# A change to a kernel

A Trainium2 kernel in raw Bass. Each change is traced through the code before it is run; then its result is given, and at the end why.

## The inputs

From the reference program:

~~~python
D_MODEL = 1024
BATCH = 1
SEQ = 256
DEPTH = 2
MIX_WIDTH = D_MODEL
RWKV_WIDTH = MIX_WIDTH // 2
HEAD_SIZE = 64
RWKV_HEADS = RWKV_WIDTH // HEAD_SIZE
DECAY_LORA = 64
AAA_LORA = 64
MV_LORA = 32
GATE_LORA = 128
RWKV_COLS = 3 * RWKV_WIDTH + DECAY_LORA + AAA_LORA + GATE_LORA
POOL_WIDTH = MIX_WIDTH - RWKV_WIDTH
POOL_WINDOWS = (2, 4, 8, 16)
POOL_GROUP = POOL_WIDTH // len(POOL_WINDOWS)
IN_COLS = RWKV_COLS + POOL_WIDTH
GN_EPS = 64e-5
NORM_EPS = 1e-6
N_KEYS = 128
N_EXPERTS = N_KEYS * N_KEYS
PEER_HEADS = 8
PEER_QDIM = 256
PEER_HALF = PEER_QDIM // 2
PEER_TOPK = 16
TOK_BLOCK = 128
N_A_LAYERS = DEPTH // 2
N_B_LAYERS = DEPTH - N_A_LAYERS
D_RNN = D_MODEL
LRU_HEADS = 4
LRU_BLOCK = D_RNN // LRU_HEADS
CONV_WIDTH = 4
LRU_C = 8.0
MLA_HEADS = 16
QK_NOPE = 64
QK_ROPE = 32
V_HEAD = 64
Q_LORA = 384
KV_LORA = 256
ROPE_THETA = 10000.0
Q_BLOCK = 128
ATTN_SCALE = 1.0 / math.sqrt(QK_NOPE + QK_ROPE)
N_EXPERTS_2 = N_KEYS * N_KEYS
PEER_HALF_2 = PEER_QDIM // 2
def setup_inputs(seed=0):
    out = dict(first_inputs(seed))
    for name, value in second_inputs(seed + 1).items():
        if name != "x":
            out[name + "_2"] = value
    return out
def setup_inputs(seed=0):
    import zlib
    import numpy as np
    out = dict(_drawn_inputs(seed))
    spreads = {}
    factors = {'ln1_g': 4.77,
     'w_up': 5.05,
     'a0': 3.014,
     'a_up': 3.254,
     'vres_down': 5.455,
     'vres_mu': 6.845,
     'vres_v0': 5.183,
     'vres_up': 5.301,
     'k_k': 43.416,
     'k_a': 4.692,
     'r_k': 3.383,
     'lnx_g': 23.485,
     'lnx_b': 21.514,
     'pool_scale': 5.471,
     'ln2_g': 3.833,
     'lnf_g': 3.636,
     'norm_mix_g_2': 2.712,
     'norm_ffn_g_2': 3.09,
     'lru_ba_2': 8.0,
     'lru_bx_2': 5.598,
     'kv_ada_b_2': 5.929,
     'kv_norm_g_2': 8.0,
     'mla_kv_latent_g_2': 7.328,
     'mla_q_latent_g_2': 8.0,
     'final_g_2': 7.761}
    for name, (base, spread) in spreads.items():
        noise = np.random.default_rng([zlib.crc32(name.encode()), seed]).standard_normal(out[name].shape)
        drawn = base * np.exp(spread * noise) if base else spread * noise
        out[name] = __import__('jax').numpy.asarray(drawn.astype(out[name].dtype))
    for name, factor in factors.items():
        out[name] = (out[name] * factor).astype(out[name].dtype)
    return out
~~~

## The kernel

This version passes the check below. Parts that the changes do not touch are left out, as marked.

~~~python
from contextlib import ExitStack, contextmanager
import numpy as np
import concourse.bass as bass
from concourse import mybir
F32 = mybir.dt.float32
F32R = mybir.dt.float32r
U32 = mybir.dt.uint32
I32 = mybir.dt.int32
ALU = mybir.AluOpType
ACT = mybir.ActivationFunctionType
AX = mybir.AxisListType
P = 128
T = 256
D = 1024
DC = D // P
TT = T // P
# ... lines 17 to 20 left out
HEADS = 8
TOPK = 16
KEYS = 128
EXPERTS = KEYS * KEYS
GN_EPS = 64e-5
EPS = 1e-6
# ... lines 27 to 32 left out
RAW = 4
# ... lines 34 to 54 left out
_cols("cq_g", 3)
_cols("freq", 1)
# ... lines 57 to 95 stand in the diff
              "Z0", "X1", "XT1", "Z1", "X2", "XT2", "Gm", "Z2", "X3", "XT3", "Z3", "X4", "XT4", "Z4", "XT5",
              "XA", "U0", "RpT", "Q", "W", "Y"):
    PRODUCTS += [(_name, 0), (_name, 1)]
BY_ACT = ("At", "Bt", "Kt", "Vt", "Gm", "XA", "U0")
NTH = {p: n for n, p in enumerate(PRODUCTS)}
# ... lines 101 to 112 left out
    turns = (count - k) // 4
# ... lines 114 to 121 left out
class Seen:
    def __init__(self, eng, chain):
        self.eng, self.chain_sem, self.base, self.here = eng, chain, {}, None
    def __call__(self, sem, k=1):
# ... lines 126 to 128 left out
        else:
            i, per, got = self.here
            got[sem.name] = got.get(sem.name, 0) + k
            at = self.base.get(sem.name, 0) + got[sem.name]
            self.eng.wait_ge(sem, at if i is None else i * per[sem.name] + at)
# ... lines 134 to 138 left out
    def link(self, ins, sem=None):
        sem = sem or self.chain_sem
        ins.then_inc(sem, 1)
        self(sem)
    @contextmanager
    def loop(self, turns, per):
        per = {s.name: k for s, k in per.items()}
        with self.eng.Fori(0, turns) as i:
            self.here = (i, per, {})
            yield i
            got = self.here[2]
        assert got == per, (got, per)
        self.here = None
        for s, k in per.items():
            self.base[s] = self.base.get(s, 0) + turns * k
def build(nc, x_in_dram, w_tiles, u_tiles, v_tiles, params, consts, lora, lru_w, mla_w, mla_uv, keys_t, pool_inv,
          positions, out):
    with ExitStack() as ctx:
        def sb(name, shape, dt=F32):
            return ctx.enter_context(nc.sbuf_tensor(name, shape, dt))
        def sem(name):
            return ctx.enter_context(nc.semaphore(name))
        arena = sb("arena", [P, KEYS * T])
        raw = sb("raw", [P, RAW, D])
        t_hi = sb("t_hi", [P, SPL, D], F32R)
# ... lines 164 to 168 left out
        cst = sb("cst", [P, 4, P])
        mods = sb("mods", [P, 2, 48])
# ... lines 171 to 177 stand in the diff
        ident, ones, head_ones, iota = (cst[:, k, :] for k in range(4))
        def pcol(name):
            a, n = PCOLS[name]
            return par[:, a:a + n]
        def carve(spec):
            at, got = 0, {}
            for name, shape in spec:
                size = int(np.prod(shape))
                v = arena[:, at:at + size]
                if len(shape) > 1:
                    names = " ".join(f"a{k}" for k in range(len(shape)))
                    v = v.rearrange(f"p ({names}) -> p {names}", **{f"a{k}": s for k, s in enumerate(shape)})
                got[name] = v
# ... lines 191 to 197 stand in the diff
                    ("a", quad), ("gate", quad), ("K", quad), ("R", quad), ("bonus", quad), ("y", quad),
                    ("lora", (20, P)), ("masks", (NCONST, CH)), ("pa", (4, T + 16)), ("pb", (4, T + 16)),
                    ("inv", quad)])
        wide = carve([("w", (DC, T))])["w"]
# ... lines 202 to 217 left out
        def ml_at(name):
            return {"uq": DC * T + 7 * T}[name]
        choice = [("s2", (P,)), ("cand", (HEADS, 256)), ("c2", (256,)), ("eq", (HEADS // 2, TOPK, TOPK)),
# ... lines 221 to 227 stand in the diff
                    ("sc", (TT, 16, P)), *choice])
        sum_sb = carve([("w", (DC, T)), ("keys", (16, P)), ("sum", (TT, D))])["sum"]
        oh1 = sb("oh1", [P, 2, 4, P])
# ... lines 231 to 236 stand in the diff
                     "Gm", "XA", "U0", "RpT", "Q"):
# ... lines 238 to 242 left out
        for k, c in enumerate(pair_at):
            c.update(A=chunks_of(rk["A"], k), B=chunks_of(rk["B"], k), K=chunks_of(rk["K"], k),
                     R=chunks_of(rk["R"], k), V=chunks_of(rk["rw"][:, 8:12, :], k))
        wa_hi, wa_lo = h_hi, h_lo
        def pair_bank(bank):
            return ps[:, bank, :].rearrange("p (j g k) -> p j g k", j=2, g=G4)
        loaded = [sem(f"loaded{k}") for k in range(RAW)]
        hi_done = sem("hi_done")
        lo_done = sem("lo_done")
        tile_used = sem("tile_used")
        taken = sem("taken")
        par_in = sem("par_in")
# ... lines 255 to 261 stand in the diff
        squares = sem("squares")
        sumsq = sem("sumsq")
        ms_ready = sem("ms_ready")
        root = sem("root")
        normed = sem("normed")
        h_up = sem("h_up")
        h_split = sem("h_split")
# ... lines 269 to 312 left out
        chosen = sem("chosen")
# ... lines 314 to 316 left out
        hot = sem("hot")
        gates_t = sem("gates_t")
        gated = sem("gated")
        wah = sem("wah")
# ... lines 321 to 327 left out
        def _(sp):
# ... lines 329 to 344 stand in the diff
                    elif source == "u":
                        src = u_tiles[bass.ds(s0 * KEYS + k, 1)].rearrange("a p n -> p (a n)")
                    else:
                        src = v_tiles[s0, :, bass.ds(k, 1), :].rearrange("p a n -> p (a n)")
                    sp.dma_start(raw[:, slot, :], src).then_inc(loaded[slot], 16)
# ... lines 350 to 353 left out
            sp.wait_ge(fin, 1)
            sp.dma_start(out, wide).then_inc(out_done, 16)
            sp.wait_ge(out_done, 16)
        @block.gpsimd
        def _(pool):
            seen = Seen(pool, chains["pool"])
            def pooling(l):
                pool.wait_ge(small_in, SMALL[f"mix{l}"])
# ... lines 362 to 366 left out
                bufs = [pa, pb]
                for k, win in enumerate(WINDOWS):
                    src, dst, back = bufs[k % 2], bufs[(k + 1) % 2], win // 2
                    seen.link(pool.tensor_tensor(dst[:, k:, 16:], src[:, k:, 16:], src[:, k:, 16 - back:16 + T - back],
                                                 ALU.add))
                    seen.link(pool.tensor_tensor(dst[:, k, 16:], dst[:, k, 16:], rk["inv"][:, k, :], ALU.mult))
                    last = pool.tensor_tensor(dst[:, k, 16:], dst[:, k, 16:], z[:, 14 + k, 1:], ALU.subtract)
# ... lines 374 to 379 stand in the diff
                if l < 2:
                    pool.dma_start(rk["lora"], lora[l]).then_inc(small_in, 16)
                    for h in (0, CH):
# ... lines 383 to 388 stand in the diff
                else:
                    a = ml_at("uq")
                    pool.dma_start(arena[:, a:a + 64 * P].rearrange("p (m k) -> p m k", k=P), mla_w).then_inc(small_in, 16)
                    pool.dma_start(ml["uv"], mla_uv).then_inc(small_in, 16)
                    pool.dma_start(ml["posi"].bitcast(I32), positions[0:1, :].broadcast_to([P, T])).then_inc(small_in, 16)
                    for tt in range(TT):
                        pool.dma_start(ml["posqi"][:, tt:tt + 1].bitcast(I32),
# ... lines 396 to 406 stand in the diff
                act.copy(t_hi[:, j % SPL, :], raw[:, j % RAW, :]).then_inc(hi_done, 1)
            def uppers(name):
                tiles_in_loops(act, *SEGS[name][:2], lambda n, j, k, i: upper(n, j, i, name))
            def project(name, take_out):
                first, count = SEGS[name][:2]
                upper(first, first, None, name)
                upper(first + 1, first + 1, None, name)
                def step(n, j, k, i):
                    upper(n, j, i, name)
                    take_out(k, j % 2).then_inc(taken, 1)
                tiles_in_loops(act, first + 2, count - 2, step)
                for k in (count - 2, count - 1):
                    act.wait_ge(tile_used, first + k + 1)
# ... lines 420 to 435 stand in the diff
            def modulate(shift):
                seen(normed)
                for c in range(DC):
                    ins = act.activation(wide[:, c, :], wide[:, c, :], ACT.Identity, bias=shift[:, c:c + 1],
                                         scale=gain[:, c:c + 1])
                seen.link(ins)
                ins = act.copy(h_hi[:, :, :], wide)
                ins.then_inc(h_up, 1)
            def split_upper(ready, k=1):
                seen(ready, k)
                act.copy(h_hi[:, :, :], wide).then_inc(h_up, 1)
            def rwkv(l):
                rw = rk["rw"]
                project(f"in{l}", lambda k, b: act.copy(rk["z"][:, at(k), 1:], ps[:, b:b + 1, 0:T]))
                seen(shifted)
                act.activation(rw[0:64, 12, :], rw[0:64, 12, :], ACT.Tanh).then_inc(lora_in, 1)
                act.activation(rw[:, 13, :], rw[:, 13, :], ACT.Sigmoid).then_inc(lora_in, 1)
                seen(lora_mm)
                for g in range(G4):
                    lo, hi = ps[:, 2 + g // 2, (g % 2) * T:(g % 2 + 1) * T], ps[:, 4 + g // 2, (g % 2) * T:(g % 2 + 1) * T]
                    d = act.activation(rk["dec"][:, g, :], lo, ACT.Sigmoid, bias=pcol(f"w0{l}")[:, g:g + 1])
                    act.activation(rk["a"][:, g, :], hi, ACT.Sigmoid, bias=pcol(f"a0{l}")[:, g:g + 1])
                for g in range(G4):
                    ins = act.copy(rk["gate"][:, g, :], ps[:, 6 + g // 2, (g % 2) * T:(g % 2 + 1) * T])
                if l:
                    for g in range(G4):
                        ins = act.activation(rk["tmp"][:, g, :], ps[:, g // 2, (g % 2) * T:(g % 2 + 1) * T], ACT.Sigmoid,
                                             bias=pcol("vres_v0")[:, g:g + 1])
                seen.link(ins)
                act.activation(rk["dec"], rk["dec"], ACT.Exp, scale=-DECAY).then_inc(lora_out, 1)
                seen(hsum)
                act.activation(rk["tmp"].rearrange("p (b g) t -> p b (g t)", b=2), ps[:, 2:4, :], ACT.Sqrt)\
                    .then_inc(hroot, 1)
                chunks(l)
                seen(hsum_in, 4)
                act.activation(rk["tmp"], rk["tmp"], ACT.Sqrt).then_inc(hroot, 1)
                seen(hsum, 3)
                split_upper(mix_ready)
            def chunks(l):
                def out_of(name, k):
                    act.wait_ge(pe_blk, l * PAIR_STEPS + NTH[name, k] + 1)
                    act.copy(pair_at[k][name], pair_bank(NTH[name, k] % 8)).then_inc(blk_copied, 1)
# ... lines 478 to 480 left out
            def lru():
# ... lines 482 to 485 left out
                act.activation(lr["sp"][:, 1, :], lr["sp"][:, 1, :], ACT.Ln, bias=ones[:, 0:1]).then_inc(sp_b, 1)
# ... lines 487 to 499 left out
            def attention():
# ... lines 501 to 507 left out
                for _ in range(2):
                    seen(ms_ready)
                    act.activation(ml["rinv"], ml["rinv"], ACT.Sqrt).then_inc(root, 1)
# ... lines 511 to 527 left out
            def peer(l):
                project(f"q{l}", lambda k, b: act.copy(tk["q"][:, at(k), :], ps[:, b:b + 1, 0:T]))
                for tt in range(TT):
                    for b in range(4):
                        seen(score_mm)
                        act.copy(tk["sc"][:, tt, 4 * b:4 * b + 4, :].rearrange("p a k -> p (a k)"),
# ... lines 534 to 544 stand in the diff
                for tt in range(TT):
                    b = STEPS * tt + SOFT + 3
                    in_loops(act, name, a, b, step)
                    a = b
                    seen(sm_in)
                    act.activation(tk["e"][:, 2], tk["e"][:, 2], ACT.Exp).then_inc(sm_exp, 1)
                in_loops(act, name, a, SC_SLOT + 2, step)
                seen(ranked)
                in_loops(act, name, SC_SLOT + 2, TK_SLOT + 2, step)
                act.wait_ge(sel_ready, TT * (l + 1))
# ... lines 555 to 578 stand in the diff
                    attention()
# ... lines 580 to 591 left out
        def _(dve):
            seen = Seen(dve, chains["dve"])
# ... lines 594 to 600 stand in the diff
                tiles_in_loops(dve, *SEGS[name][:2], lambda n, j, k, i: lower(n, j, name))
            def at(k):
                return bass.ds(k, 1) if not isinstance(k, int) else slice(k, k + 1)
            def add_products(name, gate):
                first, count = SEGS[name][:2]
                lower(first, first, name)
                lower(first + 1, first + 1, name)
                def take_out(k, b):
                    return stt(x[:, k, :], ps[:, b, 0:T], gate[:, k:k + 1], x[:, k, :], ALU.mult, ALU.add)
                for k in range(2, count):
                    lower(first + k, first + k, name)
                    take_out(k - 2, (first + k) % 2).then_inc(taken, 1)
                for k in (count - 2, count - 1):
                    dve.wait_ge(tile_used, first + k + 1)
# ... lines 615 to 624 stand in the diff
                ts(ms_all, ps[:, 2, 0:T], 1.0 / D, EPS, ALU.mult, ALU.add).then_inc(ms_ready, 1)
                seen(root)
                link(dve.reciprocal(rinv_all, rinv_all))
                return tts(wide, x[:, :, :], rinv_all.unsqueeze(1).broadcast_to([P, DC, T]), ALU.mult)
            def norm(g, scale):
                link(stt(gain[:, :], scale, 1.0, g, ALU.add, ALU.mult))
                norm_x().then_inc(normed, 1)
                split_lower()
            def split_lower():
                seen(h_up)
                tts(h_lo[:, :, :], wide, h_hi[:, :, :].bitcast(F32), ALU.subtract).then_inc(h_split, 1)
            def rwkv(l):
# ... lines 637 to 642 left out
                dve.wait_ge(taken, TAKEN[name] + count)
# ... lines 644 to 666 left out
                dec, Pc, Pinv, Pprev = rk["dec"], rk["Pc"], rk["Pinv"], rk["Pprev"]
# ... lines 668 to 671 left out
                link(dve.memset(starts(dec)[:, :, 0:1], 0.0))
# ... lines 673 to 678 stand in the diff
                link(ts(tmp, tmp, 1e-12, None, ALU.max))
                link(dve.reciprocal(tmp, tmp))
# ... lines 681 to 689 left out
                link(tts(rk["R"], r, Pc, ALU.mult))
                seen(hsum)
# ... lines 692 to 697 stand in the diff
                SU, SL, IU, M1T, M1 = (masks[:, 4 + k, :] for k in range(5))
                bc = lambda m: m.unsqueeze(1).unsqueeze(1).broadcast_to([P, 2, G4, CH])
# ... lines 700 to 705 left out
                def added(name, k, to, plus):
                    tts(pair_at[k][to], product(name, k), plus, ALU.add).then_inc(blk_out, 1)
                for k in both:
                    masked("LT", k, "LT", SU)
                for k in both:
# ... lines 711 to 715 left out
                    tts(c["XTa"], c["XTa"], bc(eye), ALU.add).then_inc(blk_out, 1)
# ... lines 717 to 742 left out
                def read_out(k):
                    cp(chunks_of(rk["y"], k), pair_bank(NTH["Y", k] % 8)).then_inc(state_out, 1)
# ... lines 745 to 934 left out
            def choose(l):
# ... lines 936 to 941 left out
                for tt in range(TT):
                    for k in range(STEPS):
# ... lines 944 to 969 left out
                        else:
# ... lines 971 to 973 left out
                            tts(e[:, 2], e[:, 2], tk["den"][:, 1, :].unsqueeze(2).broadcast_to([P, HEADS, TOPK]),
                                ALU.mult).then_inc(chosen, 1)
# ... lines 976 to 980 left out
            def gates(l):
                def hots(g, b):
                    cols = bass.ds(g * 4, 4) if not isinstance(g, int) else slice(4 * g, 4 * g + 4)
                    tts(oh1[:, b], iota.unsqueeze(1).broadcast_to([P, 4, P]),
                        sel[:, 0, cols].unsqueeze(2).broadcast_to([P, 4, P]), ALU.is_equal)
                    for q in range(4):
                        col = lambda w: sel[:, w, bass.ds(g * 4 + q, 1)] if not isinstance(g, int) \
                            else sel[:, w, 4 * g + q:4 * g + q + 1]
# ... lines 989 to 997 stand in the diff
                hots(0, 0)
                with seen.loop(n // 2 - 1, {gates_t: 2}) as i:
                    hots(i * 2 + 1, 1)
                    seen(gates_t)
                    gate(i * 2, 0)
                    hots(i * 2 + 2, 0)
                    seen(gates_t)
                    gate(i * 2 + 1, 1)
                hots(n - 1, 1)
                seen(gates_t)
                gate(n - 2, 0)
                seen(gates_t)
                gate(n - 1, 1)
            def experts_out(l):
# ... lines 1012 to 1025 stand in the diff
                for tt in range(TT):
                    for half in range(2):
# ... lines 1028 to 1033 left out
                                  x[:, 2 * m + c, :], ALU.mult, ALU.add)
                if l in (1, 3):
# ... lines 1036 to 1050 stand in the diff
                        lru()
                add_products(("out0", "out1", "lout", "wo")[l], mods[:, l % 2, 16:24])
# ... lines 1053 to 1061 stand in the diff
                    g = pcol("lnf_g" if l == 1 else "final_g")
                    for c in range(DC):
# ... lines 1064 to 1067 left out
        def _(pe):
            seen = Seen(pe, None)
            mm = pe.matmul
# ... lines 1071 to 1077 stand in the diff
                    hi = t_hi[:, j % SPL, :].rearrange("p (c m) -> p c m", c=DC)
                    lo = t_lo[:, j % SPL, :].rearrange("p (c m) -> p c m", c=DC)
                    for c in range(DC):
                        mm(o, hi[:, c, :], h_hi[:, c, :], start=(c == 0), stop=False)
                        mm(o, hi[:, c, :], h_lo[:, c, :], start=False, stop=False)
                        ins = mm(o, lo[:, c, :], h_hi[:, c, :], start=False, stop=(c == DC - 1))
                    ins.then_inc(tile_used, 1)
                if TAKEN[name] == 0:
                    step(first, first, 0, None)
# ... lines 1087 to 1106 stand in the diff
                for c in range(n):
                    ins = mm(ps[:, 2, 0:T], ones, src[:, c, :], start=(c == 0), stop=(c == n - 1))
                ins.then_inc(sumsq, 1)
            def head_sum(src, bank, wait=True):
# ... lines 1111 to 1116 left out
            def rwkv(l):
                rw, lw = rk["rw"], rk["lora"]
                products(f"in{l}")
                pe.wait_ge(small_in, SMALL[f"mix{l}"])
# ... lines 1121 to 1126 left out
                if l:
                    pe.wait_ge(taken, TAKEN["in1"] + 19)
                    for m in range(4):
                        ins = mm(ps[:, m // 2, (m % 2) * T:(m % 2 + 1) * T], lw[:, 12 + m, :], rw[:, 14, :],
                                 start=True, stop=True)
# ... lines 1132 to 1137 stand in the diff
                    if name in BY_ACT:
# ... lines 1139 to 1141 left out
                def of_chunk(name, k, j, terms):
                    bank = pair_bank(NTH[name, k] % 8)
# ... lines 1144 to 1315 left out
            def peer(l):
                products(f"q{l}")
                pe.wait_ge(keys_in, 16 * (l + 1))
                pe.wait_ge(taken, TAKEN[f"q{l}"] + 16)
                for tt in range(TT):
                    for b in range(4):
                        if tt:
                            seen(score_out)
                        for k in range(4):
                            hp = 4 * b + k
                            ins = mm(ps[:, 2 + b, k * P:(k + 1) * P], tk["q"][:, hp, tt * P:(tt + 1) * P],
# ... lines 1327 to 1374 stand in the diff
                    for tt in range(TT):
# ... lines 1376 to 1383 left out
                    ins.then_inc(tile_used, 1)
# ... lines 1385 to 1387 left out
                for m in range(4):
                    for c in range(2):
                        for tt in range(TT):
                            ins = pe.transpose(ps[:, [6, 7, 0, 1][m], c * T + tt * P:c * T + (tt + 1) * P],
                                               sum_sb[:, tt, (2 * m + c) * P:(2 * m + c + 1) * P], ident)
# ... lines 1393 to 1406 stand in the diff
                elif l == 2:
# ... lines 1408 to 1439 left out
    return np.stack([np.asarray(m, np.float32) for m in out], axis=1)
# ... lines 1441 to 1465 left out
    for n, src in (("conv_b", "lru_conv_b_2"), ("ba", "lru_ba_2"), ("bx", "lru_bx_2"), ("lam", "lru_lambda_2")):
# ... lines 1467 to 1522 left out
    return {"x_in": xt, "w_tiles": w, "u_tiles": u, "v_tiles": v, "params": par, "consts": _constants(),
            "lora": lora, "lru_w": lru, "mla_w": mla, "mla_uv": uv, "keys_t": keys, "pool_inv": inv,
            "positions": np.asarray(i["positions_2"])}
# ... lines 1526 to 1536 left out
~~~

## The check

Each version is built for the chip and then run in the instruction-level simulator with its race detector on. The run must end, and the outputs must be finite and agree with the reference within bounds. A version can fail by a data race, a semaphore race, a deadlock, NaN or inf, wrong values, a read of memory that it has not written, or a refusal by the build. The simulator fills memory that was never written with NaN and refuses most reads of bytes that still belong to an earlier tile.

## Change 1, to the kernel above

~~~diff
--- before.py
+++ after.py
@@ -57,39 +57,42 @@
 _cols("sign", 1)
 NPAR = sum(k for _, k in PCOLS.values())
 SEGS = {}
+FIRST = 16
+ADA = {}
 def _plan():
     n = w = 0
     for l in range(4):
         mix = [[("in0", 18), ("out0", 8)], [("in1", 19), ("out1", 8)],
                [("lgate", 8), ("lrec", 8), ("lout", 8)],
                [("dkv", 4), ("dq", 3), ("wo", 8)]][l]
-        for name, count in [("ada0", 48)] * (l == 0) + mix + [(f"q{l}", 16)]:
+        if l == 0:
+            ADA[0] = (w, 48)
+            w += 48
+        for name, count in mix + [(f"q{l}", 16)]:
             SEGS[name] = (n, count, "w", w)
             n, w = n + count, w + count
         SEGS[f"u{l}"] = (n, KEYS, "u", l)
         n += KEYS
         if l < 3:
-            count = 48 + 16 * (l == 2)
-            SEGS[f"ada{l + 1}"] = (n, count, "w", w)
-            n, w = n + count, w + count
+            ADA[l + 1] = (w, 48 + 16 * (l == 2))
+            w += ADA[l + 1][1]
         SEGS[f"v{l}"] = (n, KEYS, "v", l)
         n += KEYS
     return w
 NW = _plan()
 TAKEN = {}
-WHOLE = {}
-_e = _w = 0
+_e = 0
 for _name in SEGS:
-    TAKEN[_name], WHOLE[_name] = _e, _w
-    if _name.startswith("ada"):
-        _w += SEGS[_name][1]
-    elif _name[0] != "v":
+    TAKEN[_name] = _e
+    if _name[0] != "v":
         _e += SEGS[_name][1]
+TURNED = [6, 12, 18, 26]
+FOLDED = [0, 4, 10, 16, 24]
 RANK_KEYS, PAIRS, RANK_PAIRS, SOFT, LOOK_UP, CHOSEN = 0, 16, 18, 34, 35, 47
 STEPS = 48
-ROWS = [0, 6, 12, 18]
 SMALL = {"mix0": 64, "mix1": 128, "mix2": 144, "mix3": 224}
 HSPLIT = {"ffn0": 3, "ffn1": 6, "ffn2": 9, "ffn3": 13}
+EB = 4
 NCONST = 14
 PRODUCTS = []
 for _name in ("LT", "L", "L2T", "T1T", "T2T", "At", "Bt", "Kt", "Vt",
@@ -171,7 +174,7 @@
         mod_kv = sb("mod_kv", [P, 16])
         gain = sb("gain", [P, DC])
         c_act = sb("c_act", [P, 2, DC])
-        mod_row = sb("mod_row", [1, D])
+        acc = sb("acc", [P, D])
         v_first = sb("v_first", [P, G4, T])
         sel = sb("sel", [P, 3, T])
         ps = ctx.enter_context(nc.psum_tensor("ps", [P, 8, 512], F32))
@@ -191,7 +194,17 @@
                 at += size
             assert at <= KEYS * T, at
             return got
-        act_all = arena[:, :].rearrange("p (e t) -> p e t", t=T)
+        act_at = arena[:, :].rearrange("p (b q e t) -> p b q e t", b=KEYS // EB, e=EB, t=4)
+        act_quads = arena[:, :].rearrange("p (b q x) -> p b q x", b=KEYS // EB, x=4 * EB)
+        def act_slot(k, i):
+            if i is None:
+                return act_at[:, k // EB, :, k % EB, :]
+            return act_at[:, bass.ds(i + k // EB, 1), :, k % EB, :].rearrange("p b q t -> p (b q) t")
+        def act_quad(g):
+            return act_quads[:, :, g, :] if isinstance(g, int) \
+                else act_quads[:, :, bass.ds(g, 1), :].rearrange("p b q x -> p b (q x)")
+        def by_quads(v):
+            return v.rearrange("p (q t) -> p q t", t=4)
         quad = (G4, T)
         rk = carve([("A", quad), ("B", quad), ("z", (19, T + 1)), ("rw", (15, T)), ("dec", quad), ("d1", quad),
                     ("Pinv", quad), ("Pprev", quad), ("kk", quad), ("kp", quad), ("tmp", quad), ("Pc", quad),
@@ -221,7 +234,7 @@
                   ("val", (16, TOPK)), ("idx", (16, TOPK)), ("idf", (16, TOPK)), ("cs", (HEADS, TOPK)),
                   ("ci", (HEADS, TOPK)), ("hat", (2, HEADS, TOPK)), ("hatu", (2, HEADS, TOPK)),
                   ("e", (3, HEADS, TOPK)), ("den", (2, HEADS))]
-        TK_SLOT = KEYS - -(-sum(int(np.prod(shape)) for _, shape in choice) // T)
+        TK_SLOT = (KEYS - -(-sum(int(np.prod(shape)) for _, shape in choice) // T)) // EB * EB
         SC_SLOT = TK_SLOT - TT * 16 * P // T
         assert SC_SLOT > STEPS + PAIRS + 2 and TK_SLOT > TT * STEPS + 6
         tk = carve([("w", (DC, T)), ("keys", (16, P)), ("q", (16, T)), ("gap", (SC_SLOT * T - 8192,)),
@@ -231,6 +244,10 @@
         ms_all = oh1[:, 0, 0:2, :].rearrange("p a k -> p (a k)")
         rinv_all = oh1[:, 0, 2:4, :].rearrange("p a k -> p (a k)")
         oh2 = sb("oh2", [P, 2, 4, P])
+        fold_bufs = [v[:, :, :, :].rearrange("p a q k -> p (a q k)") for v in (oh1, oh2)]
+        early_bufs = [rk[n].rearrange("p g t -> p (g t)") for n in ("K", "R", "bonus", "Pprev")]
+        early_accs = [rk["y"].rearrange("p g t -> p (g t)"), acc[:, :], fold_bufs[1], fold_bufs[0]]
+        first_accs = [rk[n].rearrange("p g t -> p (g t)") for n in ("a", "gate")]
         pair_blocks += [v.rearrange("p q k -> p (q k)").rearrange("p (j g k) -> p j g k", j=2, g=G4)
                         for v in (oh1[:, 0], oh1[:, 1], oh2[:, 0], oh2[:, 1])]
         for name in ("LT", "L2T", "T1T", "T2T", "At", "Bt", "Kt", "Vt", "Xa", "Xb", "XTa", "XTb", "Z",
@@ -255,7 +272,9 @@
         x_in = sem("x_in")
         small_in = sem("small_in")
         c_ready = sem("c_ready")
-        row_out = sem("row_out")
+        folded = sem("folded")
+        ada_in = [sem(f"ada_in{k}") for k in range(4)]
+        acc_ready = sem("acc_ready")
         row_turned = sem("row_turned")
         mod_ready = sem("mod_ready")
         chains = {e: sem(f"chain_{e}") for e in ("act", "dve", "pool")}
@@ -329,16 +348,16 @@
             sp.dma_start(par[:, :], params).then_inc(par_in, 16)
             sp.dma_start(cst[:, :, :], consts[:, 0:4, :]).then_inc(par_in, 16)
             sp.dma_start(x[:, :, :], x_in_dram).then_inc(x_in, 16)
+            for k in range(FIRST):
+                if k >= RAW:
+                    sp.wait_ge(folded, k - RAW + 1)
+                sp.dma_start(raw[:, k % RAW, :], w_tiles[ADA[0][0] + k]).then_inc(loaded[k % RAW], 16)
             for name, (first, count, source, s0) in SEGS.items():
                 def load(n, j, k, i, name=name, source=source, s0=s0):
-                    if j >= RAW:
-                        last = name
-                        if i is None and n - RAW < SEGS[name][0]:
-                            last = [s for s in SEGS if SEGS[s][0] <= n - RAW][-1]
-                        if last.startswith("ada"):
-                            sp.wait_ge(tile_used, n - RAW + 1)
-                        else:
-                            sp.wait_ge(lo_done, n + (1 - RAW - WHOLE[last]))
+                    if i is None and n < RAW:
+                        sp.wait_ge(folded, FIRST - RAW + n + 1)
+                    else:
+                        sp.wait_ge(lo_done, n - RAW + 1)
                     slot = j % RAW
                     if source == "w":
                         src = w_tiles[bass.ds(s0 + k, 1)].rearrange("a p n -> p (a n)")
@@ -374,6 +393,33 @@
                     if k < len(WINDOWS) - 1:
                         seen.link(last)
                 last.then_inc(pool_ready, 1)
+            arrived = [0] * len(ada_in)
+            def fold(l, first, count, bufs, accs, acc_free):
+                def fetch(t):
+                    pool.dma_start(bufs[t % len(bufs)], w_tiles[ADA[l][0] + first + t]).then_inc(ada_in[t % len(bufs)], 16)
+                for t in range(len(bufs)):
+                    fetch(t)
+                for t in range(count):
+                    g, kc = divmod(t, 8)
+                    b = t % len(bufs)
+                    if kc == 0:
+                        acc_free(g)
+                    arrived[b] += 16
+                    pool.wait_ge(ada_in[b], arrived[b])
+                    into = accs[g % len(accs)]
+                    c = c_act[:, l // 2, kc:kc + 1].broadcast_to([P, D])
+                    if kc == 0:
+                        seen.link(pool.tensor_tensor(into, bufs[b], c, ALU.mult))
+                    else:
+                        seen.link(pool.tensor_tensor(bufs[b], bufs[b], c, ALU.mult))
+                        ins = pool.tensor_tensor(into, into, bufs[b], ALU.add)
+                        seen.link(ins, *([acc_ready] if kc == 7 else []))
+                    if t + len(bufs) < count:
+                        fetch(t + len(bufs))
+            def fold_early():
+                pool.wait_ge(c_ready, 2)
+                pool.wait_ge(folded, 4)
+                fold(0, FIRST, 32, early_bufs, early_accs, lambda g: pool.wait_ge(h_split, 1) if g == 3 else None)
             for l in range(4):
                 if l:
                     seen(arena_free)
@@ -383,6 +429,8 @@
                         pool.dma_start(rk["masks"][h:h + CH], consts[h:h + CH, 0:NCONST, h:h + CH])\
                             .then_inc(small_in, 16)
                     pool.dma_start(rk["inv"], pool_inv).then_inc(small_in, 16)
+                    if l == 0:
+                        fold_early()
                     pooling(l)
                 elif l == 2:
                     pool.dma_start(lr["wts"], lru_w).then_inc(small_in, 16)
@@ -396,11 +444,14 @@
                                        positions[0:1, tt * P:(tt + 1) * P].rearrange("a p -> p a")).then_inc(small_in, 16)
                 pool.wait_ge(h_split, HSPLIT[f"ffn{l}"])
                 pool.dma_start(tk["keys"], keys_t[l]).then_inc(keys_in, 16)
+                if l < 3:
+                    fold(l + 1, 0, ADA[l + 1][1], fold_bufs, [acc[:, :]],
+                         lambda g: pool.wait_ge(row_turned, TURNED[l] + g))
         @block.scalar
         def _(act):
             seen = Seen(act, chains["act"])
             def upper(n, j, i, name):
-                turn = (j // RAW + 1) if i is None else i + (j // RAW + 1)
+                turn = (j // RAW + 1 + FIRST // RAW) if i is None else i + (j // RAW + 1 + FIRST // RAW)
                 act.wait_ge(loaded[j % RAW], turn * 16)
                 if j >= SPL:
                     act.wait_ge(tile_used, n - SPL + 1)
@@ -420,16 +471,6 @@
                     take_out(k, (first + k) % 2).then_inc(taken, 1)
             def at(k):
                 return bass.ds(k, 1) if not isinstance(k, int) else slice(k, k + 1)
-            def rows(l):
-                first, count = SEGS[f"ada{l}"][:2]
-                def take_out(g):
-                    act.wait_ge(tile_used, first + 8 + g * 8)
-                    if not (l == 0 and isinstance(g, int)):
-                        act.wait_ge(row_turned, g + ROWS[l])
-                    act.copy(mod_row[0:1, :], ps[0:1, 6:8, :].rearrange("p a k -> p (a k)")).then_inc(row_out, 1)
-                take_out(0)
-                with act.Fori(1, count // 8) as g:
-                    take_out(g)
             def norm():
                 seen(ms_ready)
                 act.activation(rinv_all, ms_all, ACT.Sqrt).then_inc(root, 1)
@@ -534,11 +575,11 @@
                                  ps[:, 2 + b, :]).then_inc(score_out, 1)
                 name = f"u{l}"
                 first = SEGS[name][0]
-                def gelu(k, b):
-                    act.activation(act_all[:, at(k), :], ps[:, b:b + 1, 0:T], ACT.Gelu).then_inc(taken, 1)
+                def gelu(k, i, b):
+                    act.activation(act_slot(k, i), by_quads(ps[:, b, 0:T]), ACT.Gelu).then_inc(taken, 1)
                 def step(n, j, k, i):
                     upper(n, j, i, name)
-                    gelu(k - 2, j % 2)
+                    gelu(j - first - 2, i, j % 2)
                 upper(first, first, None, name)
                 upper(first + 1, first + 1, None, name)
                 a = 2
@@ -555,24 +596,21 @@
                 in_loops(act, name, TK_SLOT + 2, KEYS, step)
                 for k in (KEYS - 2, KEYS - 1):
                     act.wait_ge(tile_used, first + k + 1)
-                    gelu(k, (first + k) % 2)
-                if l < 3:
-                    rows(l + 1)
+                    gelu(k, None, (first + k) % 2)
                 name = f"v{l}"
                 first = SEGS[name][0]
                 act.wait_ge(gated, (T // 4) * (l + 1))
-                def upper_gated(k, j):
-                    act.copy(wa_hi[:, j % 4:j % 4 + 1, :], act_all[:, at(k), :]).then_inc(wah, 1)
+                def upper_gated(k, i, j):
+                    act.copy(by_quads(wa_hi[:, j % 4, :]), act_slot(k, i)).then_inc(wah, 1)
                 def step(n, j, k, i):
                     upper(n, j, i, name)
-                    upper_gated(k + 1, j + 1)
-                upper_gated(0, first)
+                    upper_gated(j - first + 1, i, j + 1)
+                upper_gated(0, None, first)
                 tiles_in_loops(act, first, KEYS - 1, step)
                 upper(first + KEYS - 1, first + KEYS - 1, None, name)
             act.wait_ge(par_in, 32)
             act.activation(c_act[:, 0, :], pcol("c0"), ACT.Silu).then_inc(c_ready, 1)
             act.activation(c_act[:, 1, :], pcol("c1"), ACT.Silu).then_inc(c_ready, 1)
-            rows(0)
             for l in range(4):
                 if l == 3:
                     modulate_for("kv")
@@ -594,7 +632,7 @@
             link = seen.link
             tts, ts, stt, cp = dve.tensor_tensor, dve.tensor_scalar, dve.scalar_tensor_tensor, dve.tensor_copy
             def lower(n, j, name):
-                dve.wait_ge(hi_done, n + (1 - WHOLE[name]))
+                dve.wait_ge(hi_done, n + 1)
                 tts(t_lo[:, j % SPL, :], raw[:, j % RAW, :], t_hi[:, j % SPL, :].bitcast(F32),
                     ALU.subtract).then_inc(lo_done, 1)
             def lowers(name):
@@ -615,10 +653,38 @@
                     take_out(k, (first + k) % 2).then_inc(taken, 1)
                 dve.wait_ge(taken, TAKEN[name] + count)
             def modulation(l):
-                dve.wait_ge(row_turned, ROWS[l] + SEGS[f"ada{l}"][1] // 8)
+                dve.wait_ge(row_turned, TURNED[l])
                 if l == 3:
                     tts(mod_kv[:, :], ps[:, 5, 48:64], pcol("kv_ada_b"), ALU.add)
                 link(tts(mods[:, l % 2, :], ps[:, 5, 0:48], pcol(f"ada_b{l}"), ALU.add), mod_ready)
+            def fold_first(a, b):
+                for k in range(a, b):
+                    dve.wait_ge(loaded[k % RAW], 16 * (k // RAW + 1))
+                    g, kc = divmod(k, 8)
+                    into, c = first_accs[g], c_act[:, 0, kc:kc + 1]
+                    if kc == 0:
+                        link(ts(into, raw[:, k % RAW, :], c, None, ALU.mult), folded)
+                    else:
+                        link(stt(into, raw[:, k % RAW, :], c, into, ALU.mult, ALU.add), folded)
+            def first_norm():
+                dve.wait_ge(x_in, 16)
+                tts(wide, x[:, :, :], x[:, :, :], ALU.mult).then_inc(squares, 1)
+                dve.wait_ge(c_ready, 2)
+                fold_first(0, 4)
+                seen(sumsq)
+                ts(ms_all, ps[:, 2, 0:T], 1.0 / D, EPS, ALU.mult, ALU.add).then_inc(ms_ready, 1)
+                fold_first(4, 7)
+                seen(root)
+                link(dve.reciprocal(rinv_all, rinv_all))
+                link(tts(wide, x[:, :, :], rinv_all.unsqueeze(1).broadcast_to([P, DC, T]), ALU.mult))
+                fold_first(7, FIRST)
+                dve.wait_ge(row_turned, 2)
+                link(tts(mods[:, 0, 0:16], ps[:, 5, 0:16], pcol("ada_b0")[:, 0:16], ALU.add))
+                stt(gain[:, :], mods[:, 0, 8:16], 1.0, pcol("mix_g0"), ALU.add, ALU.mult).then_inc(normed, 1)
+                split_lower()
+            def late_modulation():
+                dve.wait_ge(row_turned, 6)
+                tts(mods[:, 0, 16:48], ps[:, 0, 16:48], pcol("ada_b0")[:, 16:48], ALU.add)
             def norm_x():
                 tts(wide, x[:, :, :], x[:, :, :], ALU.mult).then_inc(squares, 1)
                 seen(sumsq)
@@ -673,6 +739,8 @@
                 flat = lambda b: b.rearrange("p g t -> p (g t)")
                 link(dve.tensor_tensor_scan(flat(Pc), flat(dec), flat(tmp2), 0.0, ALU.mult, ALU.add))
                 link(dve.reciprocal(Pinv, Pc))
+                if l == 0:
+                    dve.wait_ge(acc_ready, FOLDED[1])
                 dve.memset(starts(Pprev)[:, :, 0:1], 1.0)
                 link(cp(starts(Pprev)[:, :, 1:], starts(Pc)[:, :, 0:CH - 1]))
                 seen(hroot)
@@ -692,6 +760,8 @@
                 link(tts(rk["bonus"].rearrange("p (b g) t -> p b (g t)", b=2), ps[:, 4:6, :],
                          v.rearrange("p (b g) t -> p b (g t)", b=2), ALU.mult))
                 dve.wait_ge(pool_ready, l + 1)
+                if l == 0:
+                    late_modulation()
                 link(dve.memset(states, 0.0), blocks_in)
                 masks = rk["masks"]
                 eye = masks[:, 0, :]
@@ -989,9 +1059,9 @@
                         ins = ts(oh2[:, b, q, :], iota, col(1), col(2), ALU.is_equal, ALU.mult)
                     ins.then_inc(hot, 1)
                 def gate(g, b):
-                    view = act_all[:, :, bass.ds(g * 4, 4)] if not isinstance(g, int) else act_all[:, :, 4 * g:4 * g + 4]
-                    view = view.rearrange("p e t -> p t e")
-                    return tts(view, ps[:, b, :].rearrange("p (t e) -> p t e", t=4), view, ALU.mult).then_inc(gated, 1)
+                    view = act_quad(g)
+                    return tts(view, ps[:, b, :].rearrange("p (b x) -> p b x", x=4 * EB), view, ALU.mult)\
+                        .then_inc(gated, 1)
                 dve.wait_ge(sel_ready, TT * (l + 1))
                 dve.wait_ge(taken, TAKEN[f"u{l}"] + KEYS)
                 n = T // 4
@@ -1012,14 +1082,14 @@
                 name = f"v{l}"
                 first = SEGS[name][0]
                 g2 = mods[:, l % 2, 40:48]
-                def lower_gated(k, j):
+                def lower_gated(k, s, i, j):
                     dve.wait_ge(wah, k + (1 + KEYS * l))
-                    tts(wa_lo[:, j % 4:j % 4 + 1, :], act_all[:, at(k), :], wa_hi[:, j % 4:j % 4 + 1, :].bitcast(F32),
+                    tts(by_quads(wa_lo[:, j % 4, :]), act_slot(s, i), by_quads(wa_hi[:, j % 4, :].bitcast(F32)),
                         ALU.subtract).then_inc(wal, 1)
                 def step(n, j, k, i):
                     lower(n, j, name)
-                    lower_gated(k + 1, j + 1)
-                lower_gated(0, first)
+                    lower_gated(k + 1, j - first + 1, i, j + 1)
+                lower_gated(0, 0, None, first)
                 tiles_in_loops(dve, first, KEYS - 1, step)
                 lower(first + KEYS - 1, first + KEYS - 1, name)
                 dve.wait_ge(tile_used, first + KEYS)
@@ -1036,15 +1106,15 @@
                     link(ins)
                 return ins
             dve.wait_ge(par_in, 32)
-            modulation(0)
             for l in range(4):
-                if l == 0:
-                    dve.wait_ge(x_in, 16)
                 if l == 3:
                     norm(pcol("kv_g"), mod_kv[:, 8:16])
                     attention()
                 else:
-                    norm(pcol(f"mix_g{l}"), mods[:, l % 2, 8:16])
+                    if l == 0:
+                        first_norm()
+                    else:
+                        norm(pcol(f"mix_g{l}"), mods[:, l % 2, 8:16])
                     if l < 2:
                         rwkv(l)
                     else:
@@ -1053,9 +1123,9 @@
                 norm(pcol(f"ffn_g{l}"), mods[:, l % 2, 32:40])
                 lowers(f"q{l}")
                 choose(l)
-                gates(l)
                 if l < 3:
                     modulation(l + 1)
+                gates(l)
                 ins = experts_out(l)
                 if l == 1 or l == 3:
                     link(norm_x())
@@ -1071,7 +1141,7 @@
             def products(name, a=0, b=None):
                 first, count = SEGS[name][:2]
                 def step(n, j, k, i):
-                    pe.wait_ge(lo_done, n + (1 - WHOLE[name]))
+                    pe.wait_ge(lo_done, n + 1)
                     if not (TAKEN[name] == 0 and i is None and k < 2):
                         pe.wait_ge(taken, k + (TAKEN[name] - 1))
                     o = ps[:, j % 2, 0:T]
@@ -1087,20 +1157,10 @@
                     step(first + 1, first + 1, 1, None)
                     a = 2
                 in_loops(pe, name, a, b or count, step)
-            def modulate(l, n, j, kc, g, i):
-                turn = (j // RAW + 1) if i is None else i * 2 + (j // RAW + 1)
-                pe.wait_ge(loaded[j % RAW], turn * 16)
-                if kc == 0 and not (isinstance(g, int) and g == 0):
-                    turn_row(l, g - 1)
-                for half in range(2):
-                    ins = mm(ps[0:1, 6 + half, :], c_act[:, l // 2, kc:kc + 1],
-                             raw[:, j % RAW, half * 512:(half + 1) * 512], start=(kc == 0), stop=(kc == DC - 1))
-                ins.then_inc(tile_used, 1)
-            def turn_row(l, g):
-                pe.wait_ge(row_out, g + (ROWS[l] + 1))
+            def column_sums(src, bank, g):
                 for m in range(8):
-                    o = ps[:, 5, 8 * g + m:8 * g + m + 1] if isinstance(g, int) else ps[:, 5, bass.ds(g * 8 + m, 1)]
-                    ins = mm(o, mod_row[0:1, m * P:(m + 1) * P], ones[0:1, 0:1], start=True, stop=True)
+                    ins = mm(ps[:, bank, 8 * g + m:8 * g + m + 1], src[:, m * P:(m + 1) * P], ones[:, 0:1],
+                             start=True, stop=True)
                 ins.then_inc(row_turned, 1)
             def sum_squares(src, n):
                 seen(squares)
@@ -1132,6 +1192,10 @@
                 ins.then_inc(lora_mm, 1)
                 head_sum(rk["d1"], 2)
                 head_sum(rk["tmp"], 4)
+                if l == 0:
+                    for g in range(2, 6):
+                        seen(acc_ready)
+                        column_sums(early_accs[g - 2], 0, g)
                 both = (0, 1)
                 seen(blocks_in)
                 def after(name, k):
@@ -1327,48 +1391,45 @@
                                      tk["keys"][:, hp, :], start=True, stop=True)
                         ins.then_inc(score_mm, 1)
                 seen(score_out, 4)
+                marks = [(STEPS * tt + CHOSEN + 2, "chosen", tt) for tt in range(TT)]
+                if l < 3:
+                    groups = ADA[l + 1][1] // 8
+                    marks += [(18 + (96 // (groups - 1)) * g, "modulation", g) for g in range(groups)]
                 a = 0
-                for tt in range(TT):
-                    b = STEPS * tt + CHOSEN + 2
+                for b, what, k in sorted(marks):
                     products(f"u{l}", a, b)
                     a = b
+                    if what == "modulation":
+                        seen(acc_ready)
+                        column_sums(acc, 5, k)
+                        continue
                     seen(chosen)
                     for w in range(3):
-                        ins = pe.transpose(ps[:, 6 + tt, w * P:(w + 1) * P], tk["e"][:, w].rearrange("p h k -> p (h k)"), ident)
+                        ins = pe.transpose(ps[:, 6 + k, w * P:(w + 1) * P], tk["e"][:, w].rearrange("p h k -> p (h k)"), ident)
                     ins.then_inc(chosen_t, 1)
                 products(f"u{l}", a)
                 pe.wait_ge(taken, TAKEN[f"u{l}"] + KEYS)
-                turns = T // 32
-                ada, tiles = SEGS[f"ada{l + 1}"][:2] if l < 3 else (0, 0)
                 def gate(b):
                     for q in range(4):
-                        ins = mm(ps[:, b, q * P:(q + 1) * P], oh1[:, b, q, :], oh2[:, b, q, :], start=True, stop=True)
+                        ins = mm(ps[:, b, :].rearrange("p (e t) -> p e t", t=4)[:, :, q], oh1[:, b, q, :], oh2[:, b, q, :],
+                                 start=True, stop=True)
                     ins.then_inc(gates_t, 1)
                 for q in range(8):
                     seen(hot)
                     if q >= 2:
                         seen(gated)
                     gate(q % 2)
-                    if tiles:
-                        modulate(l + 1, ada + q, ada + q, q, 0, None)
-                with_tiles = tiles // 8 - 1 if tiles else 0
-                for n, some in ((with_tiles, True), (turns - 1 - with_tiles, False)):
-                    if n == 0:
-                        continue
-                    with seen.loop(n, {hot: 8, gated: 8}) as i:
-                        for q in range(8):
-                            seen(hot)
-                            seen(gated)
-                            gate(q % 2)
-                            if some:
-                                modulate(l + 1, ada + 8 + q + i * 8, ada + 8 + q, q, i + 1, i)
+                with seen.loop(T // 32 - 1, {hot: 8, gated: 8}):
+                    for q in range(8):
+                        seen(hot)
+                        seen(gated)
+                        gate(q % 2)
                 seen(gated, 2)
-                if tiles:
-                    turn_row(l + 1, tiles // 8 - 1)
-                    pe.wait_ge(mod_ready, l + 2)
+                if l < 3:
+                    pe.wait_ge(mod_ready, l + 1)
                 first = SEGS[f"v{l}"][0]
                 def step(n, j, k, i):
-                    pe.wait_ge(lo_done, n + (1 - WHOLE[f"v{l}"]))
+                    pe.wait_ge(lo_done, n + 1)
                     pe.wait_ge(wal, k + (1 + KEYS * l))
                     b = j % 4
                     one, last = (i is None and k == 0), (i is None and k == KEYS - 1)
@@ -1393,14 +1454,12 @@
                     ins.then_inc(moe_t, 1)
             pe.wait_ge(par_in, 32)
             seen(c_ready, 2)
-            for k in range(8):
-                modulate(0, k, k, k, 0, None)
-            with pe.Fori(0, 5) as i:
-                for k in range(8):
-                    modulate(0, 8 + k + i * 8, 8 + k, k, i + 1, i)
-            turn_row(0, 5)
             for l in range(4):
                 sum_squares(wide, DC)
+                if l == 0:
+                    for g in range(2):
+                        pe.wait_ge(folded, 8 * g + 8)
+                        column_sums(first_accs[g], 5, g)
                 seen(h_split)
                 if l < 2:
                     rwkv(l)
~~~

### Trace

1. Hunks in order.
- Plan: `ada*` leaves `SEGS` for `ADA`; `WHOLE` and `ROWS` go; `FIRST`, `TURNED`, `FOLDED`, `EB` arrive.
- Buffers: `mod_row` becomes `acc`.
- Arena views: `act_slot`, `act_quad`, `by_quads`; `TK_SLOT` rounded to 4.
- Aliases: `fold_bufs` (oh1, oh2), `early_bufs` (K, R, bonus, Pprev), `early_accs` (y, acc, oh2, oh1), `first_accs` (a, gate).
- Semaphores: `row_out` out; `folded`, four `ada_in`, `acc_ready` in.
- SP: 16 first loads; new slot waits.
- Pool: `fold`, `fold_early`.
- ACT: `turn` offset, `rows` removed, new slot views.
- DVE: `fold_first`, `first_norm`, `late_modulation`, a wait on `acc_ready`, `modulation` before `gates`.
- PE: `column_sums` to bank 5 or 0, marks in the u products, strided gate output.

2. Raw slots. SP loads k = 0..15; k = 4 waits `folded` 1, k = 15 waits 12. Segment tile n = 0 waits `FIRST - RAW + n + 1` = 13, the fold of k = 12 in slot 0; n = 3 waits 16. n = 4 waits `lo_done` 1. ACT asks `loaded[0]` for (0+1+4)·16 = 80, and the slot received 64 from the first loads. Counts agree. Could the `n < RAW` branch miss inside a loop? The body of `tiles_in_loops` is left out. The old load, with `ada0` at tile 0, put no wait on base j < 4, which only works if those tiles are peeled; `in0` starts at the same residue. `in0` now starting at 0 also skips `if j >= SPL` for the first tiles; SPL's value is left out, and `project` peels two.

3. Removed numbering. `tile_used`, `hi_done` and `lo_done` all count segment tiles only now, and ada tiles produce none of them. 48 and 64 are multiples of 4, so residues of j mod 4 do not move. The weight offset w runs through the same order as before (ada0, mix, q0, ada1), so DRAM addresses stay.

4. Is startup deadlocked? DVE: squares, `c_ready` 2 (ACT after par_in), folds 0..3, `sumsq` (PE, needing squares), `ms_ready`, folds 4..6, root (ACT), wide, folds 7..15, `row_turned` 2. PE after the squares waits `folded` 8, then 16, each followed by `column_sums(first_accs[g], 5, g)`. None waits on a later item. `mods[:, 0, 0:16]` is written by a linked instruction before gain reads it, and ACT reads the shift after normed.

5. Value of the fold. Old: Σ over kc and partition of c·raw, per column. New: acc[p,n] = Σ_kc c[p,kc]·raw, then lhsT = acc[:, 128 columns] against `ones[:, 0:1]` sums partitions into column 8g+m. Same number; `c_act[:, l // 2]` gets the target layer, as before. DVE's pointer scalar `c` is [P,1] fp32 and legal; Pool's operands are all SBUF, a step-0 broadcast among them.

6. Early fold. Tiles 16..47 give 4 groups. `link` on Pool makes each add complete before `fetch` overwrites its buffer. `ada_in` receives one DMA at a time per buffer, so 16·n is exact; each buffer gets 8 loads and `arrived` continues into later folds. Group g = 3 writes oh1, where ms_all and rinv_all live, and waits `h_split` 1, which DVE raises after wide was made from rinv. oh2 has no earlier user. acc and y are first written by the kc = 0 multiply, so no unwritten bytes are read.

7. Are the arena aliases free in time? ACT writes a and gate after `lora_mm`, later on PE than column sums 0 and 1. Pprev is first written under `dve.wait_ge(acc_ready, FOLDED[1])` = 4. R and bonus follow it, and the printed order puts K after it too. The definition of `tmp2` and lines 644 to 666 and 668 to 671 are left out; nothing printed makes it one of these buffers. wide covers only A and B, the first 2048 words, away from K, R, bonus, y.

8. Bank 0 sums, g = 2..5, after both head sums. in0's outputs in banks 0 and 1 were taken before the LoRA work. DVE's `late_modulation` waits `row_turned` 6, reads bank 0 columns 16:48, and the next `link(dve.memset(states, 0.0), blocks_in)` releases PE. Product ("LT",0) is NTH 0, hence bank 0, and PE stands behind `seen(blocks_in)`. VectorE's queue is strict FIFO, as the Trainium skill's PSUM page states, and the signal sits on the memset after the read. The pair blocks in oh1 and oh2 are likewise written only later.

9. Later folds. Layer 0: Pool starts at `h_split` 3, with oh1 free after the ffn norm. acc_free(0) waits row_turned 6, acc_free(5) waits 11. Marks for 6 groups: 18, 37, 56, 75, 94, 113; chosen at 49 and 97. For 8 groups: 18, 31, 44, 57, 70, 83, 96, 109. All are distinct and below 128. PE waits for Pool, and Pool only for earlier column sums: no cycle. Totals reach 12, 18, 26 = TURNED. `gates` writes oh1 only after `modulation(l + 1)` saw the total, so the moved call closes that reuse.

10. Does bank 5 clash with scores? Scores use banks 2..5, and `seen(score_out, 4)` precedes the marks. Chosen transposes use 6 and 7, u products 0 and 1. `start=True` on single columns clears bits, not data, as the Trainium skill's PSUM page says, so earlier columns stay. Before the v products PE waits `mod_ready` l+1; with `modulation(0)` gone the count after `modulation(1)` is 1. It matches.

11. New activation layout. Expert k sits in block k//4, at q·16 + (k%4)·4 + t. Loop trip i with base k gives block i + k//4, since one turn is four tiles, as `turn` uses it. The merge (b q) is over b of size 1. The last expert 127 is in block 31, ending at 32768 = KEYS·T. The gate matmul writes e·4+q; DVE reads block b, x = (e%4)·4+t, the same order as `act_quad`. Here the strided PSUM output only slows the gate matmuls.

12. Overlap with the chooser's data. A slot now spreads over its whole 1024-word block. choice sums to 5392 words, 22 slots, so TK_SLOT = 106 rounded to 104 and SC_SLOT = 88. Both are multiples of 4, so slot 87 ends at 22528 = 88·256 and slot 103 at 104·256. The asserts 88 > 68 and 104 > 102 hold. Blocks 0..7 cover wide, keys and q, whose scores finished before the u products.

13. Gate loop. PE does 8 + 7·8 = 64 = T/4; `gated` is seen 6 + 56 + 2 = 64. Loop totals of 8 and 8 satisfy the assertion. Space: [1, D] already reserved its bytes on all partitions, so acc adds nothing. Five more semaphores are few against the 256 on the core, of which some are reserved.

14. Weighing. No printed line gives a fault. The riskiest new access is the early DMA into K, R, bonus and Pprev beside DVE's layer 0 work, closed by `dve.wait_ge(acc_ready, FOLDED[1])` for the printed writers; bank 0 reuse is closed by blocks_in. Residual doubt lies in left-out lines (`tmp2`, the peeling). The forecast is a pass.

Verdict before the run: it passes the check (chance of passing: 77 in 100).

### Result

The version passed the check. It also gave the right result on a Trainium2 chip.

## Why change 1 passed

A near version failed with a data race:

~~~text
RaceCondition: Single-core race (core 0)
READ(t_hi) without proper synchronization with prior op WRITE(t_hi) which is Activation instruction #663, but this READ is only synchronized with Activation instructions through #662.
Prior Instruction I-2984 : ACT TensorCopy wait:S[tile_used]>=297 out=[dt.float32r@t_hi_set:[[2048, 128], [1, 1024]]] in=[dt.float32@raw_set+2048:[[4096, 128], [1, 1024]]]  update:S[hi_done]++1
[cut]
~~~

From that version to this one:

~~~diff
--- before.py
+++ after.py
@@ -1456,19 +1456,9 @@
             seen(c_ready, 2)
             for l in range(4):
+                sum_squares(wide, DC)
                 if l == 0:
-                    sum_squares(wide, DC)
                     for g in range(2):
                         pe.wait_ge(folded, 8 * g + 8)
                         column_sums(first_accs[g], 5, g)
-                    seen(h_split)
-                    rwkv(0)
-                    seen(h_split)
-                    products("out0")
-                    sum_squares(wide, DC)
-                    seen(h_split)
-                    peer(0)
-                    continue
-            for l in range(4):
-                sum_squares(wide, DC)
                 seen(h_split)
                 if l < 2:
~~~

The easiest place to break it was the PE program's top loop, because the tile waits in the segments it emits are absolute counts, while those through `seen` advance with each call. `pe.wait_ge(lo_done, n + 1)` protects a read of `t_hi` only if each segment is emitted once. The single `for l in range(4):` with `sum_squares(wide, DC)` and only the two `column_sums` under `if l == 0:` does that.

The near version ran layer 0 under `if l == 0:`, where `continue` ended only that trip. A second `for l in range(4):` then started at layer 0 again. Its `products("in0")` asks for `lo_done` from 1, long met, and skips `taken` for its first two tiles.

The message fits. Its row of 2048 elements gives `SPL` 2, so `tile_used` 297 means tile 298: 18 + 8 + 16 + 128 + 128, the first tile of `in1`. ACT writes that tile as #663. The repeated `in0` is ordered only by earlier signals, such as `h_split`, that is through #662. The reader is likely the PE matmul on `hi`; the message names only the write. The rule, that a wait on a count that the same engine has already waited past orders nothing new, comes from the code and the message. The near version on a chip: not run.

The trace in hindsight. The forecast was right. Steps 2 to 4 decided it: the renumbered tile counts and a startup order without a cycle; the single pass over the PE layers was assumed there, not examined.

Step 12 is false in "88 > 68": `STEPS + PAIRS + 2` is 48 + 16 + 2 = 66; the assertion holds all the same. Step 7 is false in "the printed order puts K after it too": no printed DVE line writes `rk["K"]`; that write must stand in left-out code.

Steps 2 and 7 rested on left-out lines: the peeling in `tiles_in_loops`, and `tmp2`. The pass settles both for the simulator, and the chip gave the right result. The message adds that `SPL` is 2, matching the two peeled tiles.

To carry over. When a change restructures an engine's layer loop while its waits are absolute tile counts, check that each segment is emitted exactly once on that engine, since a replayed segment's waits are already met and order nothing.
